# A change to a kernel

A Trainium2 kernel in Tile for eight cores. Each change is traced through the code before it is run; then its result is given, and at the end why.

## The inputs

From the reference program:

~~~python
D_MODEL = 1024
BATCH = 1
SEQ = 256
DEPTH = 1
D_MIX = 2 * D_MODEL
D_SSD = D_MIX // 2
D_SC = D_MIX - D_SSD
SSD_HEADDIM = 64
SSD_HEADS = D_SSD // SSD_HEADDIM
SSD_GROUPS = 4
SSD_HPG = SSD_HEADS // SSD_GROUPS
SSD_STATE = 128
SSD_CONV = 4
D_XBC = D_SSD + 2 * SSD_GROUPS * SSD_STATE
CHUNK = 128
SC_GROUPS = 16
SC_CONV = 3
N_META = 16
META_PAD = CHUNK - N_META
IN_COLS = D_SSD + D_XBC + SSD_HEADS + 3 * D_SC
N_EXPERT_GROUPS = 4
EXPERTS_PER_GROUP = 4
N_EXPERTS = N_EXPERT_GROUPS * EXPERTS_PER_GROUP
TOP_K = 2
D_EXPERT = 512
EPS = 1e-6
kernel_name = "hymba_ssd_shortconv_hier_moe_block"
_drawn_inputs = setup_float32
def setup_float32(seed: int = 0) -> dict:
    key = jax.random.key(0)
    ks = jax.random.split(key, 24)
    f32 = jnp.float32
    nrm = lambda k, shp, s: (jax.random.normal(k, shp, f32) * s)
    dt0 = jnp.exp(jax.random.uniform(ks[6], (DEPTH, SSD_HEADS), f32, np.log(1e-3), np.log(1e-1)))
    return {
        "x": jax.random.normal(ks[0], (BATCH, SEQ, D_MODEL), f32),
        "meta_tokens": nrm(ks[1], (N_META, D_MODEL), 1.0),
        "norm_mix": 1.0 + nrm(ks[2], (DEPTH, D_MODEL), 0.02),
        "w_in": nrm(ks[3], (DEPTH, D_MODEL, IN_COLS), D_MODEL ** -0.5),
        "ssd_conv_w": nrm(ks[4], (DEPTH, SSD_CONV, D_XBC), SSD_CONV ** -0.5),
        "ssd_conv_b": nrm(ks[5], (DEPTH, D_XBC), 0.02),
        "dt_bias": dt0 + jnp.log(-jnp.expm1(-dt0)),
        "A_log": jnp.log(jax.random.uniform(ks[7], (DEPTH, SSD_HEADS), f32, 1.0, 16.0)),
        "D_skip": 1.0 + nrm(ks[8], (DEPTH, SSD_HEADS), 0.1),
        "ssd_norm": 1.0 + nrm(ks[9], (DEPTH, D_SSD), 0.02),
        "sc_conv_w": nrm(ks[10], (DEPTH, SC_CONV, D_SC), SC_CONV ** -0.5),
        "sc_norm": 1.0 + nrm(ks[11], (DEPTH, D_SC), 0.02),
        "w_out": nrm(ks[12], (DEPTH, D_MIX, D_MODEL), D_MIX ** -0.5),
        "norm_ffn": 1.0 + nrm(ks[13], (DEPTH, D_MODEL), 0.02),
        "router_group_w": nrm(ks[14], (DEPTH, D_MODEL, N_EXPERT_GROUPS), D_MODEL ** -0.5),
        "router_group_b": nrm(ks[15], (DEPTH, N_EXPERT_GROUPS), 0.01),
        "router_expert_w": nrm(ks[16], (DEPTH, D_MODEL, N_EXPERTS), D_MODEL ** -0.5),
        "router_expert_b": nrm(ks[17], (DEPTH, N_EXPERTS), 0.01),
        "expert_w_gate": nrm(ks[18], (DEPTH, N_EXPERTS, D_MODEL, D_EXPERT), D_MODEL ** -0.5),
        "expert_w_up": nrm(ks[19], (DEPTH, N_EXPERTS, D_MODEL, D_EXPERT), D_MODEL ** -0.5),
        "expert_w_down": nrm(ks[20], (DEPTH, N_EXPERTS, D_EXPERT, D_MODEL), D_EXPERT ** -0.5),
        "norm_final": 1.0 + nrm(ks[21], (D_MODEL,), 0.02),
    }
def setup_float32(seed=0):
    import zlib
    import numpy as np
    out = dict(_drawn_inputs(seed))
    spreads = {}
    factors = {'ssd_conv_b': 2.734,
     'ssd_norm': 2.791,
     'sc_norm': 4.348,
     'norm_ffn': 3.066,
     'router_group_b': 64.0,
     'router_expert_b': 6.744,
     'norm_final': 7.586}
    for name, (base, spread) in spreads.items():
        noise = np.random.default_rng([zlib.crc32(name.encode()), seed]).standard_normal(out[name].shape)
        drawn = base * np.exp(spread * noise) if base else spread * noise
        out[name] = __import__('jax').numpy.asarray(drawn.astype(out[name].dtype))
    for name, factor in factors.items():
        out[name] = (out[name] * factor).astype(out[name].dtype)
    return out
def setup_inputs():
    return {k: jnp.asarray(v).astype(jnp.bfloat16) for k, v in setup_float32(0).items()}
~~~

## The kernel

This version passes the check below. Parts that the changes do not touch are left out, as marked.

~~~python
import numpy as np
import ml_dtypes
import concourse.bass as bass
from concourse import mybir
F32 = mybir.dt.float32
BF = mybir.dt.bfloat16
I32 = mybir.dt.int32
AF = mybir.ActivationFunctionType
OP = mybir.AluOpType
AX = mybir.AxisListType
EPS = 1e-6
DEPTH = 4
def input_shard_spec():
    e = (None, ("core_a", "core_b", "hbm"), None, None)
    return {"expert_w_gate": e, "expert_w_up": e, "expert_w_down": e}
def _consts():
    p = np.arange(128)
    ident = np.eye(128, dtype=np.float32)
    triu = (p[:, None] <= p[None, :]).astype(np.float32)
    iota1 = np.broadcast_to(np.arange(1, 65, dtype=np.float32), (128, 64))
    kmask = np.zeros((128, 3, 2), np.float32)
    kmask[:16, 0] = 0.125
# ... lines 23 to 26 left out
    lim = np.where(p[:, None] <= p[None, :], 0.0, -1e30)
# ... lines 28 to 34 left out
def kernel(tc, ins, outs):
    nc = tc.nc
    V, S, G, T, SP = nc.vector, nc.scalar, nc.gpsimd, nc.tensor, nc.sync
# ... lines 38 to 47 left out
    ):
        _n = [0]
        def ps(shape, dt=F32):
            _n[0] += 1
            return pp.tile(shape, dt, name=f"ps{_n[0]}", tag="ps")
        def st(shape, dt, name):
            return sb.tile(shape, dt, name=name)
        wk = st([128, 512], BF, "wk")
        V.memset(wk[:], 0.0)
        wkp = pw.tile([128, 512], F32, name="wkp")
        def keep_warm(n):
            for _ in range(n):
                T.matmul(wkp[:], wk[:, 0:128], wk[:], start=True, stop=True)
        keep_warm(5)
        pid = nc.partition_id([mybir.EngineType.SP, mybir.EngineType.Pool, mybir.EngineType.DVE])
        grp = pid // 2
        xin, w_in = ins["x"], ins["w_in"]
        xn = st([128, 2, 1024], BF, "xn")
        mt = st([16, 1024], BF, "mt")
        nm = st([8, 128], BF, "nm")
        cf = st([128, 262], F32, "cf")
        cb = st([128, 704], BF, "cb")
        onesf = st([128, 128], F32, "onesf")
        V.memset(onesf[:], 1.0)
        mhalf = st([128, 8], F32, "mhalf")
        V.memset(mhalf[:], -0.5)
        ssq = st([128, 3], F32, "ssq")
        V.memset(ssq[:], 1.0)
        warm = st([128, 1], F32, "warm")
        S.dma_start(out=cb[:, 0:128], in_=cb_dram[:, 0:128])
        S.dma_start(out=nm[:], in_=ins["norm_mix"][0].rearrange("(r c) -> r c", c=128))
# ... lines 79 to 81 left out
        S.dma_start(out=mt[:], in_=ins["meta_tokens"][:, :])
        S.dma_start(out=cf[:], in_=cf_dram[:, :])
        S.dma_start(out=cb[:, 128:704], in_=cb_dram[:, 128:704])
        wz = st([128, 8, 130], BF, "wz")
        wB, wC, wX, wc, wh, wb = (st([128, 8, 128], BF, "w" + c) for c in ("B", "C", "X", "c", "h", "b"))
        def wcol(off, n):
            return w_in[0, :, bass.ds(off, n)].rearrange("(k p) c -> p k c", p=128)
        SP.dma_start(out=wz[:, :, 0:128], in_=wcol(pid * 128, 128))
# ... lines 90 to 95 left out
        SP.dma_start(out=wb[:], in_=wcol(3088 + pid * 128, 128))
        def bc(ap, n):
            return ap.partition_broadcast(n)
        prow = st([26, 128], BF, "prow")
        S.dma_start(out=prow[18:26, :], in_=ins["norm_ffn"][0].rearrange("(r c) -> r c", c=128))
# ... lines 101 to 106 left out
        G.dma_start(out=dtb[:], in_=bc(ins["dt_bias"][0, bass.ds(pid * 2, 2)], 128))
        G.dma_start(out=alog[:], in_=bc(ins["A_log"][0, bass.ds(pid * 2, 2)], 128))
# ... lines 109 to 111 left out
        G.dma_start(out=prow[15:18, :], in_=ins["sc_conv_w"][0, :, bass.ds(pid * 128, 128)])
        G.dma_start(out=dsk[:], in_=bc(ins["D_skip"][0, bass.ds(pid * 2, 2)], 128))
        G.dma_start(out=gsc[:], in_=bc(ins["sc_norm"][0, bass.ds(pid * 128, 128)], 128))
        G.dma_start(out=gss[:], in_=bc(ins["ssd_norm"][0, bass.ds(pid * 128, 128)], 128))
        xo = st([32, 1024], BF, "xo")
        wr = st([128, 8, 20], BF, "wr")
        rbias = st([32, 20], BF, "rbias")
        gfin = st([32, 1024], BF, "gfin")
# ... lines 120 to 122 left out
        def load(o, i):
            ins_ = SP.dma_start(out=o, in_=i).ins
            if len(stream) >= DEPTH:
                tc.add_manual_dep(
                    ins_, stream[-DEPTH],
                    mybir.DependencyInfo(mybir.DependencyClass.Sync, mybir.DependencyReason.DATA),
                    reason="bounded queue of weight loads",
                )
            stream.append(ins_.name)
        def load_wo(lo, hi):
            for k in range(lo, hi):
                load(wo[:, k, :], wov[:, k, :])
# ... lines 135 to 153 left out
        identf, triu, iota1 = cf[:, 0:128], cf[:, 128:256], cb[:, 640:704]
        kmask = cf[:, 256:262].rearrange("p (a b) -> p a b", b=2)
        ident, striu, onesb, lim = cb[:, 0:128], cb[:, 128:256], cb[:, 256:384], cb[:, 384:512]
# ... lines 157 to 159 left out
        U = st([128, 2, 1024], BF, "U")
# ... lines 161 to 164 left out
            replica_groups=[list(range(8))],
            shared_outs=[r0[:], r1[:], U[:], cw_all[:], r3[0][:], r3[1][:], r4[:]],
            sems=7,
        ) as cc:
            sems = cc.sems
            junk = st([128, 1024], BF, "junk")
            junk2 = junk
            gmp = ps([128, 8], BF)
            T.transpose(gmp[:], nm[:], ident[0:8, 0:8])
            gm = st([128, 8], F32, "gm")
            V.tensor_copy(gm[:], gmp[:])
            V.scalar_tensor_tensor(
                out=junk2[0:16, :], in0=mt[:], scalar=1.0, in1=mt[:], op0=OP.mult, op1=OP.mult,
                accum_out=ssq[0:16, 0:1],
            )
            S.activation(junk, xn[:, 0, :], AF.Square, accum_out=ssq[:, 1:2])
            uh = st([128, 8, 272], BF, "uh")
            ul = st([128, 8, 272], BF, "ul")
            mg = st([128, 8, 16], F32, "mg")
            for k0 in (0, 2, 4, 6):
                tp = ps([128, 2, 256], BF)
                for b in range(2):
                    for k in range(2):
                        T.transpose(
                            tp[:, k, b * 128 : b * 128 + 128], xn[:, b, (k0 + k) * 128 : (k0 + k) * 128 + 128], ident,
                        )
                for k in range(2):
                    S.activation(uh[:, k0 + k, 16:272], tp[:, k, :], AF.Copy, scale=gm[:, k0 + k : k0 + k + 1])
                for k in range(2):
                    V.scalar_tensor_tensor(
                        out=ul[:, k0 + k, 16:272], in0=tp[:, k, :], scalar=gm[:, k0 + k : k0 + k + 1],
                        in1=uh[:, k0 + k, 16:272], op0=OP.mult, op1=OP.subtract,
                    )
            mp = ps([128, 8, 16], BF)
            for k in range(8):
                T.transpose(mp[:, k, :], mt[:, k * 128 : k * 128 + 128], ident[0:16, 0:16])
            V.tensor_tensor(out=mg[:], in0=mp[:], in1=gm[:, 0:8].unsqueeze(2).to_broadcast([128, 8, 16]), op=OP.mult)
            V.tensor_copy(uh[:, :, 0:16], mg[:])
            V.tensor_tensor(out=ul[:, :, 0:16], in0=mg[:], in1=uh[:, :, 0:16], op=OP.subtract)
            S.activation(junk, xn[:, 1, :], AF.Square, accum_out=ssq[:, 2:3])
            rr = st([128, 3], F32, "rr")
            rh = st([128, 3], F32, "rh")
            V.tensor_scalar(out=ssq[:], in0=ssq[:], scalar1=1.0 / 1024, scalar2=EPS, op0=OP.mult, op1=OP.add)
            G.tensor_tensor(out=rr[:], in0=ssq[:], in1=mhalf[:, 0:3], op=OP.pow)
            G.tensor_scalar(out=rh[:], in0=rr[:], scalar1=0.5, scalar2=None, op0=OP.mult)
            zP = [ps([128, 130]) for _ in range(2)]
            for k in range(8):
                for b in range(2):
                    for i, u in enumerate((uh, ul)):
                        T.matmul(
                            zP[b][:], u[:, k, 16 + b * 128 : 144 + b * 128], wz[:, k, :],
                            start=(k == 0 and i == 0), stop=(k == 7 and i == 1),
                        )
            dtm = ps([128, 2])
            for k in range(8):
                for i, u in enumerate((uh, ul)):
                    T.matmul(
                        dtm[:], u[:, k, 0:128], wz[:, k, 128:130],
                        start=(k == 0 and i == 0), stop=(k == 7 and i == 1),
                    )
            pcp = ps([128, 26], BF)
# ... lines 226 to 237 left out
            sct = [pc[:, 15 + j : 16 + j] for j in range(3)]
            def proj(w):
                p = ps([128, 272])
                for k in range(8):
                    for i, u in enumerate((uh, ul)):
                        T.matmul(p[:], w[:, k, :], u[:, k, :], start=(k == 0 and i == 0), stop=(k == 7 and i == 1))
                return p
# ... lines 245 to 252 left out
            rb2 = st([128, 272], F32, "rb2")
            def conv_scale(i, p):
                V.tensor_tensor(out=v[i][:, 3:275], in0=p[:], in1=rb[:], op=OP.mult)
            def conv_first(i):
                V.tensor_scalar(out=acc[i][:], in0=v[i][:, 3:275], scalar1=taps[i][3], scalar2=cbi[i], op0=OP.mult, op1=OP.add)
            def conv_tap(i, j):
                V.scalar_tensor_tensor(
                    out=acc[i][:], in0=v[i][:, j : j + 272], scalar=taps[i][j], in1=acc[i][:], op0=OP.mult, op1=OP.add,
                )
            def conv_tanh(i):
                S.activation(th[i][:], acc[i][:], AF.Tanh, scale=0.5)
            def silu2(i):
                V.scalar_tensor_tensor(out=xbc[i][:], in0=th[i][:], scalar=1.0, in1=acc[i][:], op0=OP.add, op1=OP.mult)
            dtv = st([128, 3, 2], F32, "dtv")
# ... lines 267 to 281 left out
            V.scalar_tensor_tensor(out=sp1[:], in0=dtv[:], scalar=-1.0, in1=dtv[:], op0=OP.mult, op1=OP.min)
            S.activation(sp1[:], sp1[:], AF.Exp)
            S.activation(rb[:], rbp[:], AF.Copy)
            for b in range(2):
                S.activation(zt[:, b, :], zP[b][:, 0:128], AF.Tanh, scale=rh[:, 1 + b : 2 + b])
            S.activation(sp2[:], sp1[:], AF.Ln, bias=1.0)
            for b in range(2):
                S.activation(zs[:, b, :], zP[b][:, 0:128], AF.Copy, scale=rh[:, 1 + b : 2 + b])
            S.activation(warm[:], onesf[:, 0:1], AF.Exp)
            G.tensor_tensor(out=rb2[:], in0=rb[:], in1=rb[:], op=OP.mult)
            G.tensor_tensor(out=sz[:], in0=zt[:], in1=zs[:], op=OP.mult)
            G.tensor_tensor(out=sz[:], in0=sz[:], in1=zs[:], op=OP.add)
            D2 = st([128, 2], F32, "D2")
            G.tensor_scalar(out=D2[:], in0=dsk[:], scalar1=0.5, scalar2=None, op0=OP.mult)
            pB = proj(wB)
            pC = proj(wC)
            conv_scale(0, pB)
            V.scalar_tensor_tensor(out=dtk[:], in0=dtv[:], scalar=0.0, in1=sp2[:], op0=OP.max, op1=OP.add)
            conv_first(0)
            V.tensor_tensor(out=dtk[:], in0=dtk[:], in1=kmask, op=OP.mult)
            conv_tap(0, 2)
            V.tensor_tensor(out=dA[:], in0=dtk[:], in1=negA[:].unsqueeze(1).to_broadcast([128, 3, 2]), op=OP.mult)
            conv_tap(0, 1)
            conv_tap(0, 0)
            conv_tanh(0)
            cs = ps([128, 12])
            dA6 = dA[:].rearrange("p a b -> p (a b)")
            T.matmul(cs[:, 0:6], triu, dA6, start=True, stop=True)
            T.matmul(cs[:, 6:12], onesf[:], dA6, start=True, stop=True)
            ar = ps([128, 2, 256])
            ard = ps([128, 2, 256])
            for dst in (ar, ard):
                for h in range(2):
                    for kt in (1, 2):
                        sl = slice((kt - 1) * 128, kt * 128)
                        T.matmul(
                            dst[:, h, sl], dA[:, kt, h : h + 1].to_broadcast([128, 128]), triu,
                            start=True, stop=(dst is ar),
                        )
                        if dst is ard:
                            T.matmul(dst[:, h, sl], ident, lim, start=False, stop=True)
            pX = proj(wX)
            ncs = st([128, 12], F32, "ncs")
            dd = st([128, 3, 2], F32, "dd")
            de = st([128, 2], F32, "de")
            conv_scale(1, pC)
            V.tensor_scalar(out=ncs[:], in0=cs[:], scalar1=-1.0, scalar2=None, op0=OP.mult)
            conv_first(1)
            V.tensor_tensor(out=dd[:].rearrange("p a b -> p (a b)"), in0=ncs[:, 0:6], in1=ncs[:, 6:12], op=OP.subtract)
            conv_tap(1, 2)
            V.tensor_tensor(out=de[:], in0=dd[:, 0, :], in1=ncs[:, 8:10], op=OP.subtract)
            conv_tap(1, 1)
            silu2(0)
            conv_tap(1, 0)
            L = st([128, 2, 640], F32, "L")
            def decay(h):
                S.activation(L[:, h, 0:128], ard[:, h, 0:128], AF.Exp, bias=ncs[:, 2 + h : 3 + h])
                S.activation(L[:, h, 128:256], ar[:, h, 128:256], AF.Exp, bias=dd[:, 1, h : h + 1])
                S.activation(L[:, h, 256:384], ard[:, h, 128:256], AF.Exp, bias=ncs[:, 4 + h : 5 + h])
                S.activation(L[:, h, 384:512], ar[:, h, 0:128], AF.Exp, bias=dd[:, 0, h : h + 1])
                S.activation(L[:, h, 512:640], ar[:, h, 128:256], AF.Exp, bias=de[:, h : h + 1])
            decay(0)
            conv_tanh(1)
            pcc = proj(wc)
            vc = st([128, 272], F32, "vc")
            conv_scale(2, pX)
            conv_first(2)
            silu2(1)
            conv_tap(2, 2)
            V.tensor_tensor(out=vc[:], in0=pcc[:], in1=rb2[:], op=OP.mult)
            conv_tap(2, 1)
            conv_tap(2, 0)
            decay(1)
            conv_tanh(2)
            cb1 = ps([128, 384])
            cb2 = ps([128, 256])
            T.matmul(cb1[:, 0:256], B2[:, 16:144], C2[:, 16:272], start=True, stop=True)
            T.matmul(cb1[:, 256:384], B2[:, 144:272], C2[:, 144:272], start=True, stop=True)
            T.matmul(cb2[:], B2[:, 0:128], C2[:, 16:272], start=True, stop=True)
            phh = proj(wh)
            M = st([128, 2, 640], F32, "M")
            V.tensor_tensor(out=M[:, :, 0:384], in0=cb1[:].unsqueeze(1).to_broadcast([128, 2, 384]), in1=L[:, :, 0:384], op=OP.mult)
            silu2(2)
            V.tensor_tensor(out=M[:, :, 384:640], in0=cb2[:].unsqueeze(1).to_broadcast([128, 2, 256]), in1=L[:, :, 384:640], op=OP.mult)
            xtp = ps([128, 3, 128])
            for kt, c0 in enumerate((0, 16, 144)):
                T.transpose(xtp[:, kt, :], X2[:, c0 : c0 + 128], identf)
            xdt = st([128, 3, 128], F32, "xdt")
            xD = st([128, 2, 128], F32, "xD")
            for h in range(2):
                hs = slice(h * 64, h * 64 + 64)
                S.activation(xD[:, :, hs], xtp[:, 1:3, hs], AF.Copy, scale=D2[:, h : h + 1])
                for kt in range(3):
                    S.activation(xdt[:, kt, hs], xtp[:, kt, hs], AF.Copy, scale=dtk[:, kt, h : h + 1])
            bP = ps([128, 2, 128])
            for b in range(2):
                for k in range(8):
                    for i, u in enumerate((uh, ul)):
                        T.matmul(
                            bP[:, b, :], u[:, k, 16 + b * 128 : 144 + b * 128], wb[:, k, :],
                            start=(k == 0 and i == 0), stop=(k == 7 and i == 1),
                        )
            V.tensor_tensor(out=vc[:], in0=vc[:], in1=phh[:], op=OP.mult)
            sv = st([128, 256], F32, "sv")
            V.tensor_scalar(out=sv[:], in0=vc[:, 16:272], scalar1=sct[2], scalar2=None, op0=OP.mult)
            for j in (1, 0):
                V.scalar_tensor_tensor(out=sv[:], in0=vc[:, 14 + j : 270 + j], scalar=sct[j], in1=sv[:], op0=OP.mult, op1=OP.add)
            bs = st([128, 2, 128], F32, "bs")
            for b in range(2):
                S.activation(bs[:, b, :], bP[:, b, :], AF.Copy, scale=rr[:, 1 + b : 2 + b])
            yp = ps([128, 2, 128])
            for qt in range(2):
                T.matmul(yp[:, qt, :], identf, xD[:, qt, :], start=(qt == 0), stop=False, skip_group_check=True)
            for h in range(2):
                for qt, blks in enumerate((((0, 1), (384, 0)), ((128, 1), (256, 2), (512, 0)))):
                    for i, (o, kt) in enumerate(blks):
                        T.matmul(
                            yp[:, qt, h * 64 : h * 64 + 64], M[:, h, o : o + 128], xdt[:, kt, h * 64 : h * 64 + 64],
                            start=False, stop=(i == len(blks) - 1), skip_group_check=True,
                        )
            svp = ps([128, 2, 128])
            for b in range(2):
                T.transpose(svp[:, b, :], sv[:, b * 128 : b * 128 + 128], identf)
            y1 = st([128, 2, 128], F32, "y1")
            s1 = st([128, 2, 129], F32, "s1")
            V.tensor_tensor(out=y1[:], in0=yp[:], in1=sz[:], op=OP.mult)
            for b in range(2):
                S.activation(junk[:, 0:128], y1[:, b, :], AF.Square, accum_out=s1[:, b, 128:129])
            V.tensor_tensor(out=s1[:, :, 0:128], in0=y1[:], in1=gss[:].unsqueeze(1).to_broadcast([128, 2, 128]), op=OP.mult)
            n1 = cc.remote_dma_broadcast_einops(r1[:], s1[:], remote_sem=sems[1], rearrange="R (S a) b f -> S (b a) R f", sizes={"a": 16})
            cc.wait_inc(sems[1], n1, acquire=[r1[:]])
# ... lines 413 to 415 left out
            s0 = st([128, 2, 128], F32, "s0")
            V.tensor_tensor(out=ysc[:], in0=svp[:], in1=bs[:], op=OP.mult)
            S.activation(ysq[:], ysc[:].rearrange("p b c -> p (b c)"), AF.Square)
            V.tensor_reduce(out=s4[:], in_=ysq[:].rearrange("p (g c) -> p g c", c=64), axis=AX.X, op=OP.add)
            V.tensor_scalar(out=s4[:], in0=s4[:], scalar1=1.0 / 64, scalar2=EPS, op0=OP.mult, op1=OP.add)
            V.tensor_tensor(out=ysc[:], in0=ysc[:], in1=gsc[:].unsqueeze(1).to_broadcast([128, 2, 128]), op=OP.mult)
            G.tensor_tensor(out=s4[:], in0=s4[:], in1=mhalf[:, 0:4], op=OP.pow)
            V.tensor_tensor(
                out=s0[:].rearrange("p b (g c) -> p (b g) c", c=64), in0=ysc[:].rearrange("p b (g c) -> p (b g) c", c=64),
                in1=s4[:].unsqueeze(2).to_broadcast([128, 4, 64]), op=OP.mult,
            )
            n0 = cc.remote_dma_broadcast_einops(r0[:], s0[:], remote_sem=sems[0], rearrange="R (S a) b f -> S (b a) R f", sizes={"a": 16})
            cc.wait_inc(sems[0], n0, acquire=[r0[:]])
            wrf = st([128, 8, 20], F32, "wrf")
            V.tensor_copy(wrf[:], wr[:])
            gf32 = gfin
            V.tensor_scalar(out=gf32[:], in0=gfin[:], scalar1=32.0, scalar2=None, op0=OP.mult)
            hp = [ps([128, 4, 64]) for _ in range(2)]
            for m in range(8):
                T.matmul(
                    hp[m // 4][:, m % 4, :], xo[:, m * 128 : m * 128 + 128], iz, start=(m % 4 == 0), stop=False,
                    skip_group_check=True,
                )
            yT = st([128, 16, 64], BF, "yT")
            def wout(k, m, last=False):
                T.matmul(
                    hp[m // 4][:, m % 4, :], wo[:, k, m * 128 : m * 128 + 128], yT[:, k, :],
                    start=False, stop=last, skip_group_check=True,
                )
            keep_warm(10)
            st4 = st([32, 4], F32, "st4")
            r1v = r1[:].rearrange("p (g e) f -> p g e f", e=2)
            V.tensor_tensor(out=st4[:], in0=r1v[:, :, 0, 128], in1=r1v[:, :, 1, 128], op=OP.add)
            V.tensor_scalar(out=st4[:], in0=st4[:], scalar1=1.0 / 256, scalar2=EPS, op0=OP.mult, op1=OP.add)
            G.tensor_tensor(out=st4[:], in0=st4[:], in1=mhalf[0:32, 0:4], op=OP.pow)
            dg = st([32, 4, 32], F32, "dg")
            V.tensor_tensor(
                out=dg[:], in0=identf[0:32, 0:32].unsqueeze(1).to_broadcast([32, 4, 32]),
                in1=st4[:].unsqueeze(2).to_broadcast([32, 4, 32]), op=OP.mult,
            )
            sdp = ps([128, 8, 32])
            for r in range(8):
                T.transpose(sdp[:, r, :], r1[:, r, 0:128], identf[0:32, 0:32])
            keep_warm(4)
            rgp = ps([128, 4, 32])
            T.matmul(rgp[:], onesf[0:32, :], dg[:].rearrange("p g t -> p (g t)"), start=True, stop=True)
            rgb = st([128, 4, 32], F32, "rgb")
            S.activation(rgb[:], rgp[:], AF.Copy)
            scp = ps([128, 8, 32])
            for r in range(8):
                T.transpose(scp[:, r, :], r0[:, r, :], identf[0:32, 0:32])
            yn = st([128, 8, 32], F32, "yn")
            V.tensor_tensor(
                out=yn[:].rearrange("p (g e) t -> p g e t", e=2), in0=sdp[:].rearrange("p (g e) t -> p g e t", e=2),
                in1=rgb[:].unsqueeze(2).to_broadcast([128, 4, 2, 32]), op=OP.mult,
            )
            S.activation(yT[:, 0:8, 0:32], yn[:], AF.Copy)
            V.tensor_tensor(out=yT[:, 0:8, 32:64], in0=yn[:], in1=yT[:, 0:8, 0:32], op=OP.subtract)
            S.activation(yT[:, 8:16, 0:32], scp[:], AF.Copy)
            V.tensor_tensor(out=yT[:, 8:16, 32:64], in0=scp[:], in1=yT[:, 8:16, 0:32], op=OP.subtract)
            for k in range(8):
                for m in range(8):
                    wout(k, m)
            for m in range(8):
                for k in range(8, 16):
                    wout(k, m, k == 15 and m % 4 == 3)
            hT = st([128, 8, 32], F32, "hT")
            hg = st([128, 8, 32], F32, "hg")
            hsq = st([128, 8, 32], F32, "hsq")
            for i in range(2):
                sl = slice(4 * i, 4 * i + 4)
                V.tensor_reduce(out=hT[:, sl], in_=hp[i][:].rearrange("p m (s t) -> p m t s", s=2), axis=AX.X, op=OP.add)
                S.activation(hsq[:, sl], hT[:, sl], AF.Square)
                V.tensor_tensor(
                    out=hg[:, sl], in0=hT[:, sl], in1=pc[:, 18 + 4 * i : 22 + 4 * i].unsqueeze(2).to_broadcast([128, 4, 32]),
                    op=OP.mult,
                )
# ... lines 493 to 529 left out
            cmb = st([32, 16], F32, "cmb")
            V.scalar_tensor_tensor(out=cmb[:], in0=em[:], scalar=t8[:, 1:2], in1=eex[:], op0=OP.is_ge, op1=OP.mult, accum_out=esum[:])
            V.tensor_tensor(out=esum[:], in0=esum[:], in1=gsum[:], op=OP.mult)
            V.reciprocal(esum[:], esum[:])
            V.tensor_scalar(out=s2w[:], in0=cmb[:], scalar1=esum[:], scalar2=None, op0=OP.mult)
            n2 = cc.remote_dma_broadcast_einops(U[:], s2[:], remote_sem=sems[2], repeat="R (b a) f -> S (R a) b f", sizes={"a": 16})
            cc.wait_inc(sems[2], n2, acquire=[U[:]])
            n5 = cc.remote_dma_broadcast_einops(cw_all[:], s2w[:], remote_sem=sems[5], repeat="R (b a) f -> S (R a) b f", sizes={"a": 16})
            cc.wait_inc(sems[5], n5, acquire=[cw_all[:]])
            hn = st([32, 1024], BF, "hn")
            for i in range(2):
                hnp = ps([32, 512])
                for m in range(4):
                    T.transpose(hnp[:, m * 128 : m * 128 + 128], hT[:, 4 * i + m, :], identf)
                S.activation(hn[:, i * 512 : i * 512 + 512], hnp[:], AF.Copy)
            keep_warm(6)
            sel = cw_all[:, :, bass.ds(pid * 2, 2)]
            msk = st([128, 2, 2], BF, "msk")
            V.tensor_scalar(out=msk[:], in0=sel, scalar1=0.0, scalar2=None, op0=OP.is_gt)
            pos = ps([128, 4])
            mskf = msk[:].rearrange("p b e -> p (b e)")
            T.matmul(pos[:], striu, mskf, start=True, stop=False, skip_group_check=True)
            T.matmul(pos[:, 2:4], onesb, msk[:, 0, :], start=False, stop=True, skip_group_check=True)
            posm = st([128, 4], F32, "posm")
            V.scalar_tensor_tensor(out=posm[:], in0=pos[:], scalar=1.0, in1=mskf, op0=OP.add, op1=OP.mult)
            P = st([128, 2, 128], BF, "P")
            Pw = st([128, 2, 128], BF, "Pw")
            for b in range(2):
                for e in range(2):
                    j = 2 * b + e
                    V.tensor_scalar(out=P[:, b, e * 64 : e * 64 + 64], in0=iota1, scalar1=posm[:, j : j + 1], scalar2=None, op0=OP.is_equal)
            Xg = st([128, 8, 128], BF, "Xg")
            for i in range(4):
                xp = ps([128, 2, 128])
                for m in range(2):
                    for b in range(2):
                        T.matmul(
                            xp[:, m, :], U[:, b, (2 * i + m) * 128 : (2 * i + m) * 128 + 128], P[:, b, :],
                            start=(b == 0), stop=(b == 1),
                        )
                if i % 2 == 0:
                    S.activation(Xg[:, 2 * i : 2 * i + 2, :], xp[:], AF.Copy)
                else:
                    V.tensor_copy(Xg[:, 2 * i : 2 * i + 2, :], xp[:])
            selw = st([128, 2, 2], F32, "selw")
            V.tensor_scalar(out=selw[:], in0=sel, scalar1=0.5, scalar2=None, op0=OP.mult)
            selwf = selw[:].rearrange("p b e -> p (b e)")
            for b in range(2):
# ... lines 578 to 583 left out
            Sc = st([128, 2, 128], BF, "Sc")
            def scatter_matrix():
                spp = ps([128, 2, 128], BF)
                for b in range(2):
                    T.transpose(spp[:, b, :], Pw[:, b, :], ident)
                V.tensor_copy(Sc[:], spp[:])
            H = st([128, 2, 4, 64], BF, "H")
# ... lines 591 to 606 left out
            Y = st([128, 1024], BF, "Y")
# ... lines 608 to 623 left out
            for c in range(2):
                for b in range(2):
                    op_ = ps([128, 512])
                    T.matmul(op_[:], Sc[:, b, :], Y[:, c * 512 : c * 512 + 512], start=True, stop=True)
                    if b == 0:
                        S.activation(s3c[c][:, b, :], op_[:], AF.Copy)
                    else:
                        V.tensor_copy(s3c[c][:, b, :], op_[:])
            for c in range(2):
                n3 = cc.remote_dma_broadcast_einops(
                    r3[c][:], s3c[c][:], remote_sem=sems[(3, 6)[c]], rearrange="R (S a) b f -> S (R a) b f", sizes={"a": 16}
                )
                cc.wait_inc(sems[(3, 6)[c]], n3, acquire=[r3[c][:]])
            keep_warm(8)
            fsq = st([32, 2], F32, "fsq")
            ft = xo
            for c in range(2):
                for b in range(2):
                    T.matmul(fp[c][:], selb[:, b * 32 : b * 32 + 32], r3[c][:, b, :], start=False, stop=(b == 1))
            def sq(c):
                S.activation(junk[0:32, 0:512], fp[c][:], AF.Square, accum_out=fsq[:, c : c + 1])
            def scaled(c):
                V.tensor_tensor(out=ft[:, c * 512 : c * 512 + 512], in0=fp[c][:], in1=gf32[:, c * 512 : c * 512 + 512], op=OP.mult)
            sq(0)
            scaled(1)
            sq(1)
            scaled(0)
            fr = st([32, 1], F32, "fr")
            V.tensor_scalar(out=fr[:], in0=fsq[:, 0:1], scalar1=fsq[:, 1:2], scalar2=1024.0 * EPS, op0=OP.add, op1=OP.add)
            G.tensor_tensor(out=fr[:], in0=fr[:], in1=mhalf[0:32, 0:1], op=OP.pow)
            s4o = s2
            V.tensor_scalar(out=s4o[:], in0=ft[:], scalar1=fr[:], scalar2=None, op0=OP.mult)
            n4 = cc.remote_dma_broadcast_einops(r4[:], s4o[:], remote_sem=sems[4], repeat="R (b a) f -> S (R a) b f", sizes={"a": 16})
            cc.wait_inc(sems[4], n4, acquire=[r4[:]])
            for b in range(2):
                (SP, S)[b].dma_start(out=out[0, b * 128 : b * 128 + 128, :], in_=r4[:, b, :])
~~~

## The check

Each version is built for the chip and then run in the instruction-level simulator with its race detector on. The run must end, and the outputs must be finite and agree with the reference within bounds. A version can fail by a data race, a semaphore race, a deadlock, NaN or inf, wrong values, a read of memory that it has not written, or a refusal by the build. The simulator fills memory that was never written with NaN and refuses most reads of bytes that still belong to an earlier tile. Tile gives a tile its slot at its first write; tiles of one tag take their slots in the order in which the code first writes them, while other ready work may be reordered; a deadlock over slots is found when the kernel is built.

## Change 1, to the kernel above

~~~diff
--- before.py
+++ after.py
@@ -58,7 +58,7 @@
         def keep_warm(n):
             for _ in range(n):
                 T.matmul(wkp[:], wk[:, 0:128], wk[:], start=True, stop=True)
-        keep_warm(5)
+        keep_warm(7)
         pid = nc.partition_id([mybir.EngineType.SP, mybir.EngineType.Pool, mybir.EngineType.DVE])
         grp = pid // 2
         xin, w_in = ins["x"], ins["w_in"]
@@ -168,16 +168,22 @@
         ) as cc:
             sems = cc.sems
             junk = st([128, 1024], BF, "junk")
-            junk2 = junk
+            Xg = st([128, 8, 128], BF, "Xg")
+            junk2 = Xg[:].rearrange("p k t -> p (k t)")
             gmp = ps([128, 8], BF)
             T.transpose(gmp[:], nm[:], ident[0:8, 0:8])
             gm = st([128, 8], F32, "gm")
             V.tensor_copy(gm[:], gmp[:])
             V.scalar_tensor_tensor(
-                out=junk2[0:16, :], in0=mt[:], scalar=1.0, in1=mt[:], op0=OP.mult, op1=OP.mult,
-                accum_out=ssq[0:16, 0:1],
+                out=junk2, in0=xn[:, 1, :], scalar=1.0, in1=xn[:, 1, :], op0=OP.mult, op1=OP.mult,
+                accum_out=ssq[:, 2:3],
             )
-            S.activation(junk, xn[:, 0, :], AF.Square, accum_out=ssq[:, 1:2])
+            S.activation(junk[:], xn[:, 0, :], AF.Square, accum_out=ssq[:, 1:2])
+            rr = st([128, 3], F32, "rr")
+            rh = st([128, 3], F32, "rh")
+            V.tensor_scalar(out=ssq[:, 1:3], in0=ssq[:, 1:3], scalar1=1.0 / 1024, scalar2=EPS, op0=OP.mult, op1=OP.add)
+            G.tensor_tensor(out=rr[:, 1:3], in0=ssq[:, 1:3], in1=mhalf[:, 0:2], op=OP.pow)
+            G.tensor_scalar(out=rh[:, 1:3], in0=rr[:, 1:3], scalar1=0.5, scalar2=None, op0=OP.mult)
             uh = st([128, 8, 272], BF, "uh")
             ul = st([128, 8, 272], BF, "ul")
             mg = st([128, 8, 16], F32, "mg")
@@ -201,12 +207,9 @@
             V.tensor_tensor(out=mg[:], in0=mp[:], in1=gm[:, 0:8].unsqueeze(2).to_broadcast([128, 8, 16]), op=OP.mult)
             V.tensor_copy(uh[:, :, 0:16], mg[:])
             V.tensor_tensor(out=ul[:, :, 0:16], in0=mg[:], in1=uh[:, :, 0:16], op=OP.subtract)
-            S.activation(junk, xn[:, 1, :], AF.Square, accum_out=ssq[:, 2:3])
-            rr = st([128, 3], F32, "rr")
-            rh = st([128, 3], F32, "rh")
-            V.tensor_scalar(out=ssq[:], in0=ssq[:], scalar1=1.0 / 1024, scalar2=EPS, op0=OP.mult, op1=OP.add)
-            G.tensor_tensor(out=rr[:], in0=ssq[:], in1=mhalf[:, 0:3], op=OP.pow)
-            G.tensor_scalar(out=rh[:], in0=rr[:], scalar1=0.5, scalar2=None, op0=OP.mult)
+            S.activation(junk[0:16, :], mt[:], AF.Square, accum_out=ssq[0:16, 0:1])
+            V.tensor_scalar(out=ssq[:, 0:1], in0=ssq[:, 0:1], scalar1=1.0 / 1024, scalar2=EPS, op0=OP.mult, op1=OP.add)
+            G.tensor_tensor(out=rr[:, 0:1], in0=ssq[:, 0:1], in1=mhalf[:, 0:1], op=OP.pow)
             zP = [ps([128, 130]) for _ in range(2)]
             for k in range(8):
                 for b in range(2):
@@ -293,6 +296,7 @@
             G.tensor_tensor(out=sz[:], in0=sz[:], in1=zs[:], op=OP.add)
             D2 = st([128, 2], F32, "D2")
             G.tensor_scalar(out=D2[:], in0=dsk[:], scalar1=0.5, scalar2=None, op0=OP.mult)
+            wrf = st([128, 8, 20], F32, "wrf")
             pB = proj(wB)
             pC = proj(wC)
             conv_scale(0, pB)
@@ -304,91 +308,81 @@
             conv_tap(0, 1)
             conv_tap(0, 0)
             conv_tanh(0)
+            pX = proj(wX)
             cs = ps([128, 12])
             dA6 = dA[:].rearrange("p a b -> p (a b)")
             T.matmul(cs[:, 0:6], triu, dA6, start=True, stop=True)
             T.matmul(cs[:, 6:12], onesf[:], dA6, start=True, stop=True)
             ar = ps([128, 2, 256])
-            ard = ps([128, 2, 256])
-            for dst in (ar, ard):
-                for h in range(2):
-                    for kt in (1, 2):
-                        sl = slice((kt - 1) * 128, kt * 128)
-                        T.matmul(
-                            dst[:, h, sl], dA[:, kt, h : h + 1].to_broadcast([128, 128]), triu,
-                            start=True, stop=(dst is ar),
-                        )
-                        if dst is ard:
-                            T.matmul(dst[:, h, sl], ident, lim, start=False, stop=True)
-            pX = proj(wX)
+            for h in range(2):
+                for kt in (1, 2):
+                    T.matmul(
+                        ar[:, h, (kt - 1) * 128 : kt * 128], dA[:, kt, h : h + 1].to_broadcast([128, 128]), triu,
+                        start=(h == 0 and kt == 1), stop=True, skip_group_check=True,
+                    )
             ncs = st([128, 12], F32, "ncs")
             dd = st([128, 3, 2], F32, "dd")
             de = st([128, 2], F32, "de")
+            L = st([128, 2, 640], F32, "L")
             conv_scale(1, pC)
+            conv_first(1)
+            silu2(0)
+            conv_tap(1, 2)
+            conv_tap(1, 1)
+            conv_tap(1, 0)
+            conv_tanh(1)
+            conv_scale(2, pX)
             V.tensor_scalar(out=ncs[:], in0=cs[:], scalar1=-1.0, scalar2=None, op0=OP.mult)
-            conv_first(1)
+            conv_first(2)
             V.tensor_tensor(out=dd[:].rearrange("p a b -> p (a b)"), in0=ncs[:, 0:6], in1=ncs[:, 6:12], op=OP.subtract)
-            conv_tap(1, 2)
+            conv_tap(2, 2)
             V.tensor_tensor(out=de[:], in0=dd[:, 0, :], in1=ncs[:, 8:10], op=OP.subtract)
-            conv_tap(1, 1)
-            silu2(0)
-            conv_tap(1, 0)
-            L = st([128, 2, 640], F32, "L")
-            def decay(h):
-                S.activation(L[:, h, 0:128], ard[:, h, 0:128], AF.Exp, bias=ncs[:, 2 + h : 3 + h])
+            silu2(1)
+            conv_tap(2, 1)
+            conv_tap(2, 0)
+            for h in range(2):
                 S.activation(L[:, h, 128:256], ar[:, h, 128:256], AF.Exp, bias=dd[:, 1, h : h + 1])
-                S.activation(L[:, h, 256:384], ard[:, h, 128:256], AF.Exp, bias=ncs[:, 4 + h : 5 + h])
                 S.activation(L[:, h, 384:512], ar[:, h, 0:128], AF.Exp, bias=dd[:, 0, h : h + 1])
                 S.activation(L[:, h, 512:640], ar[:, h, 128:256], AF.Exp, bias=de[:, h : h + 1])
-            decay(0)
-            conv_tanh(1)
+            conv_tanh(2)
             pcc = proj(wc)
+            for h in range(2):
+                for kt in range(2):
+                    T.matmul(
+                        ar[:, h, kt * 128 : kt * 128 + 128], ident, lim, start=False, stop=True, skip_group_check=True
+                    )
             vc = st([128, 272], F32, "vc")
-            conv_scale(2, pX)
-            conv_first(2)
-            silu2(1)
-            conv_tap(2, 2)
-            V.tensor_tensor(out=vc[:], in0=pcc[:], in1=rb2[:], op=OP.mult)
-            conv_tap(2, 1)
-            conv_tap(2, 0)
-            decay(1)
-            conv_tanh(2)
+            for h in range(2):
+                S.activation(L[:, h, 0:128], ar[:, h, 0:128], AF.Exp, bias=ncs[:, 2 + h : 3 + h])
+                S.activation(L[:, h, 256:384], ar[:, h, 128:256], AF.Exp, bias=ncs[:, 4 + h : 5 + h])
             cb1 = ps([128, 384])
             cb2 = ps([128, 256])
             T.matmul(cb1[:, 0:256], B2[:, 16:144], C2[:, 16:272], start=True, stop=True)
             T.matmul(cb1[:, 256:384], B2[:, 144:272], C2[:, 144:272], start=True, stop=True)
             T.matmul(cb2[:], B2[:, 0:128], C2[:, 16:272], start=True, stop=True)
             phh = proj(wh)
+            silu2(2)
+            V.tensor_tensor(out=vc[:], in0=pcc[:], in1=rb2[:], op=OP.mult)
             M = st([128, 2, 640], F32, "M")
             V.tensor_tensor(out=M[:, :, 0:384], in0=cb1[:].unsqueeze(1).to_broadcast([128, 2, 384]), in1=L[:, :, 0:384], op=OP.mult)
-            silu2(2)
             V.tensor_tensor(out=M[:, :, 384:640], in0=cb2[:].unsqueeze(1).to_broadcast([128, 2, 256]), in1=L[:, :, 384:640], op=OP.mult)
             xtp = ps([128, 3, 128])
             for kt, c0 in enumerate((0, 16, 144)):
                 T.transpose(xtp[:, kt, :], X2[:, c0 : c0 + 128], identf)
             xdt = st([128, 3, 128], F32, "xdt")
             xD = st([128, 2, 128], F32, "xD")
+            V.tensor_tensor(
+                out=xdt[:].rearrange("p a (h c) -> p a h c", c=64), in0=xtp[:].rearrange("p a (h c) -> p a h c", c=64),
+                in1=dtk[:].unsqueeze(3).to_broadcast([128, 3, 2, 64]), op=OP.mult,
+            )
             for h in range(2):
                 hs = slice(h * 64, h * 64 + 64)
                 S.activation(xD[:, :, hs], xtp[:, 1:3, hs], AF.Copy, scale=D2[:, h : h + 1])
-                for kt in range(3):
-                    S.activation(xdt[:, kt, hs], xtp[:, kt, hs], AF.Copy, scale=dtk[:, kt, h : h + 1])
-            bP = ps([128, 2, 128])
-            for b in range(2):
-                for k in range(8):
-                    for i, u in enumerate((uh, ul)):
-                        T.matmul(
-                            bP[:, b, :], u[:, k, 16 + b * 128 : 144 + b * 128], wb[:, k, :],
-                            start=(k == 0 and i == 0), stop=(k == 7 and i == 1),
-                        )
             V.tensor_tensor(out=vc[:], in0=vc[:], in1=phh[:], op=OP.mult)
             sv = st([128, 256], F32, "sv")
             V.tensor_scalar(out=sv[:], in0=vc[:, 16:272], scalar1=sct[2], scalar2=None, op0=OP.mult)
             for j in (1, 0):
                 V.scalar_tensor_tensor(out=sv[:], in0=vc[:, 14 + j : 270 + j], scalar=sct[j], in1=sv[:], op0=OP.mult, op1=OP.add)
-            bs = st([128, 2, 128], F32, "bs")
-            for b in range(2):
-                S.activation(bs[:, b, :], bP[:, b, :], AF.Copy, scale=rr[:, 1 + b : 2 + b])
             yp = ps([128, 2, 128])
             for qt in range(2):
                 T.matmul(yp[:, qt, :], identf, xD[:, qt, :], start=(qt == 0), stop=False, skip_group_check=True)
@@ -399,6 +393,17 @@
                             yp[:, qt, h * 64 : h * 64 + 64], M[:, h, o : o + 128], xdt[:, kt, h * 64 : h * 64 + 64],
                             start=False, stop=(i == len(blks) - 1), skip_group_check=True,
                         )
+            bP = ps([128, 2, 128])
+            for b in range(2):
+                for k in range(8):
+                    for i, u in enumerate((uh, ul)):
+                        T.matmul(
+                            bP[:, b, :], u[:, k, 16 + b * 128 : 144 + b * 128], wb[:, k, :],
+                            start=(k == 0 and i == 0), stop=(k == 7 and i == 1),
+                        )
+            bs = st([128, 2, 128], F32, "bs")
+            for b in range(2):
+                S.activation(bs[:, b, :], bP[:, b, :], AF.Copy, scale=rr[:, 1 + b : 2 + b])
             svp = ps([128, 2, 128])
             for b in range(2):
                 T.transpose(svp[:, b, :], sv[:, b * 128 : b * 128 + 128], identf)
@@ -426,10 +431,7 @@
             )
             n0 = cc.remote_dma_broadcast_einops(r0[:], s0[:], remote_sem=sems[0], rearrange="R (S a) b f -> S (b a) R f", sizes={"a": 16})
             cc.wait_inc(sems[0], n0, acquire=[r0[:]])
-            wrf = st([128, 8, 20], F32, "wrf")
-            V.tensor_copy(wrf[:], wr[:])
             gf32 = gfin
-            V.tensor_scalar(out=gf32[:], in0=gfin[:], scalar1=32.0, scalar2=None, op0=OP.mult)
             hp = [ps([128, 4, 64]) for _ in range(2)]
             for m in range(8):
                 T.matmul(
@@ -442,12 +444,16 @@
                     hp[m // 4][:, m % 4, :], wo[:, k, m * 128 : m * 128 + 128], yT[:, k, :],
                     start=False, stop=last, skip_group_check=True,
                 )
-            keep_warm(10)
+            S.activation(warm[:], onesf[:, 0:1], AF.Sqrt)
+            G.tensor_copy(wrf[:], wr[:])
+            G.tensor_scalar(out=gf32[:], in0=gfin[:], scalar1=32.0, scalar2=None, op0=OP.mult)
+            keep_warm(12)
             st4 = st([32, 4], F32, "st4")
             r1v = r1[:].rearrange("p (g e) f -> p g e f", e=2)
             V.tensor_tensor(out=st4[:], in0=r1v[:, :, 0, 128], in1=r1v[:, :, 1, 128], op=OP.add)
             V.tensor_scalar(out=st4[:], in0=st4[:], scalar1=1.0 / 256, scalar2=EPS, op0=OP.mult, op1=OP.add)
-            G.tensor_tensor(out=st4[:], in0=st4[:], in1=mhalf[0:32, 0:4], op=OP.pow)
+            S.activation(st4[:], st4[:], AF.Sqrt)
+            V.reciprocal(st4[:], st4[:])
             dg = st([32, 4, 32], F32, "dg")
             V.tensor_tensor(
                 out=dg[:], in0=identf[0:32, 0:32].unsqueeze(1).to_broadcast([32, 4, 32]),
@@ -456,7 +462,7 @@
             sdp = ps([128, 8, 32])
             for r in range(8):
                 T.transpose(sdp[:, r, :], r1[:, r, 0:128], identf[0:32, 0:32])
-            keep_warm(4)
+            keep_warm(3)
             rgp = ps([128, 4, 32])
             T.matmul(rgp[:], onesf[0:32, :], dg[:].rearrange("p g t -> p (g t)"), start=True, stop=True)
             rgb = st([128, 4, 32], F32, "rgb")
@@ -472,7 +478,9 @@
             S.activation(yT[:, 0:8, 0:32], yn[:], AF.Copy)
             V.tensor_tensor(out=yT[:, 0:8, 32:64], in0=yn[:], in1=yT[:, 0:8, 0:32], op=OP.subtract)
             S.activation(yT[:, 8:16, 0:32], scp[:], AF.Copy)
+            S.activation(warm[:], onesf[:, 0:1], AF.Exp)
             V.tensor_tensor(out=yT[:, 8:16, 32:64], in0=scp[:], in1=yT[:, 8:16, 0:32], op=OP.subtract)
+            keep_warm(4)
             for k in range(8):
                 for m in range(8):
                     wout(k, m)
@@ -542,7 +550,7 @@
                 for m in range(4):
                     T.transpose(hnp[:, m * 128 : m * 128 + 128], hT[:, 4 * i + m, :], identf)
                 S.activation(hn[:, i * 512 : i * 512 + 512], hnp[:], AF.Copy)
-            keep_warm(6)
+            keep_warm(11)
             sel = cw_all[:, :, bass.ds(pid * 2, 2)]
             msk = st([128, 2, 2], BF, "msk")
             V.tensor_scalar(out=msk[:], in0=sel, scalar1=0.0, scalar2=None, op0=OP.is_gt)
@@ -558,7 +566,6 @@
                 for e in range(2):
                     j = 2 * b + e
                     V.tensor_scalar(out=P[:, b, e * 64 : e * 64 + 64], in0=iota1, scalar1=posm[:, j : j + 1], scalar2=None, op0=OP.is_equal)
-            Xg = st([128, 8, 128], BF, "Xg")
             for i in range(4):
                 xp = ps([128, 2, 128])
                 for m in range(2):
@@ -634,7 +641,8 @@
                     r3[c][:], s3c[c][:], remote_sem=sems[(3, 6)[c]], rearrange="R (S a) b f -> S (R a) b f", sizes={"a": 16}
                 )
                 cc.wait_inc(sems[(3, 6)[c]], n3, acquire=[r3[c][:]])
-            keep_warm(8)
+            S.activation(warm[:], onesf[:, 0:1], AF.Sqrt)
+            keep_warm(9)
             fsq = st([32, 2], F32, "fsq")
             ft = xo
             for c in range(2):
@@ -650,7 +658,8 @@
             scaled(0)
             fr = st([32, 1], F32, "fr")
             V.tensor_scalar(out=fr[:], in0=fsq[:, 0:1], scalar1=fsq[:, 1:2], scalar2=1024.0 * EPS, op0=OP.add, op1=OP.add)
-            G.tensor_tensor(out=fr[:], in0=fr[:], in1=mhalf[0:32, 0:1], op=OP.pow)
+            S.activation(fr[:], fr[:], AF.Sqrt)
+            V.reciprocal(fr[:], fr[:])
             s4o = s2
             V.tensor_scalar(out=s4o[:], in0=ft[:], scalar1=fr[:], scalar2=None, op0=OP.mult)
             n4 = cc.remote_dma_broadcast_einops(r4[:], s4o[:], remote_sem=sems[4], repeat="R (b a) f -> S (R a) b f", sizes={"a": 16})
~~~

### Trace

1. The hunks in order.
 - `keep_warm(5)` becomes 7: bank of `wkp`.
 - Norm hunk: `junk2` becomes a view of `Xg`; VectorE squares `xn[:, 1, :]` into `ssq[:, 2:3]`; `rr`, `rh` columns 1:3 are formed early.
 - After the transposes: ScalarE squares `mt`; column 0 of `ssq` and `rr` is formed there; the full-width trio is deleted.
 - `wrf` is declared earlier.
 - SSD hunk: `pX` moves before `cs`; `ard` is removed and `ar` later receives `lim`; convolutions, exponentials and the `vc` multiply are reordered; `xdt` becomes one VectorE multiply; `bP`, `bs` move after `yp`.
 - `wrf` and `gf32` work moves to GpSimd; warm Sqrt/Exp activations are added.
 - `st4` and `fr` use Sqrt and reciprocal.
 - Other `keep_warm` counts change, one call is new; the late `Xg` declaration goes.

2. `keep_warm` writes `wkp[:]`, [128, 512] F32, exactly 2048 bytes, one bank of pool `pw`. Every trip has `start=True` and no printed line reads `wkp`. The new call before `wout` falls while `hp` is accumulating; could its clear hit `hp`? The Trainium skill's PSUM page limits the clear to the bank written, and `hp` tiles come from `pp`, so the two live tiles are in different banks. Counts alone change nothing else.

3. `junk2 = Xg[:].rearrange("p k t -> p (k t)")` is 8*128 = 1024 BF elements, matching `xn[:, 1, :]`. Does the scratch spoil the later real use? `Xg` is overwritten by i = 0..3, each writing k = 2i..2i+1, so all eight slices are replaced before an expert matmul can want them. The declaration moved, so it is still one tile under one name, and Tile orders the rewrite after the scratch write. `junk[:]` against `junk` is the same full access.

4. `ssq` by column: memset to 1.0, then column 2 from VectorE's `accum_out`, column 1 from ScalarE's. `ssq[:, 1:3]` is scaled and offset, then `rr[:, 1:3]` uses `mhalf[:, 0:2]`, shape [128, 2] against [128, 2]. Later, rows 0:16 of column 0 come from `mt`; rows 16..127 still hold 1.0, so `rr[:, 0:1]` is finite everywhere. No column is scaled twice: 1:3 once, 0:1 once.

5. Is a column lost? `rh[:, 0:1]` is no longer written. The printed readers are `scale=rh[:, 1 + b : 2 + b]`, b = 0, 1, that is columns 1 and 2. The lines around `dtv` and `rb` are left out, so a column-0 read there cannot be settled; the printed code shows none. Each column of `rr` is written ahead of every printed reader of it.

6. `ar` is [128, 2, 256] F32, 2048 bytes, one bank. The first trip, h=0 kt=1, has `start=True`; trips (0,2), (1,1), (1,2) have `start=False`. Do the latter add to old contents? The skill's PSUM page says the first clears the bits of the whole bank over the quadrants written, here all four; a later write onto clear bits overwrites. The four slices are disjoint: 0:128, 128:256, 256:384, 384:512. Each gets a clean value and sets its bits.

7. Then `ident, lim` with `start=False` touches the same four slices; bits are set, so `lim` is added, giving the old `ard`. The unmasked reads are L 128:256, 384:512 and 512:640 for both h, traced before these matmuls; the masked reads, L 0:128 and 256:384, are traced after. Could a masked add pass an unmasked read? The reads are ScalarE and the add is TensorE on the same tile, a write-after-read that Tile tracks and orders. Does a `stop=True` before the add matter? The skill's PSUM page says `last_mm` has no effect on the bits. All five blocks of `L` are filled per h, with the same bias columns as before: `dd[:, 1]`, `dd[:, 0]`, `de`, `ncs` 2+h and 4+h. Unmasked entries add 0.0; masked ones become about -1e30 and exponentiate to 0, as the removed tile did.

8. Slots of tag `ps`. The pool size is not printed. New first-write order: pB, pC, pX, cs, ar, pcc, cb1, cb2, phh, xtp, yp, bP, svp, hp, hp. One bank goes to `wkp`, so at most seven remain. Taking seven: cb2 needs pB (freed by `conv_scale(0)`), phh needs pC, xtp needs pX (`conv_scale(2)`), yp needs cs (`ncs`), bP needs ar (the last masked exponential) or pcc (the `vc` multiply), whichever is freed first, svp needs the other, the hp pair needs cb1 and cb2 (`M`).

9. Does any release wait on a later matmul? `ar` waits for the lim matmuls, which precede cb1 on TensorE and wait only for exponentials fed by `ncs`, `dd`, `de`. Those need cs and VectorE work on pC and pX, all earlier. The `vc` multiply with pcc now follows `silu2(2)`, which needs `conv_tanh(2)`, fed by pX; nothing there needs svp. `M` needs `L` and cb1, cb2, both before phh. The chain has no back edge, and one fewer tile is requested than before. With fewer slots, six for instance, xtp would wait for cs, and yp and bP for ar and pcc, in whichever order those are freed: still earlier work.

10. `xdt`: out and in0 view [128, 3, 2, 64]; in1 is `dtk[:].unsqueeze(3)` broadcast to the same. `dtk` is multiplied by `kmask` of [128, 3, 2], so the shape fits, and element (kt, h) scales columns h*64..h*64+63, as the removed loop did. One input is PSUM, the other SBUF, which the VectorE rule allows. Does the pattern have too many dimensions? It has partition plus three free dimensions, within three 3-D patterns. VectorE and ScalarE both read the `xtp` bank; Tile serializes a same-bank pair of engines within a tensor, so no collision.

11. `bP` moved behind `yp`: its b=0 group ends before b=1 clears the bank, and b=0 is not accumulated again. `bs` is written before `ysc` reads it. `yp` itself is unchanged and `xD`, `xdt`, `M` are all written first.

12. GpSimd takes `tensor_copy(wrf, wr)` and `tensor_scalar` in place on `gfin`: all SBUF, so no operand of that engine is in PSUM. `wrf` is filled before the router section in code order, and `scaled` reads `gf32` much later. The loads of `wr` and `gfin` are left out, but a read after their DMA writes is ordered by Tile.

13. `st4` after +EPS is positive; Sqrt then reciprocal equals pow -0.5. `fr` likewise, with 1024*EPS added. Is the accuracy at risk? The skill's ScalarE page measures sqrt at most 58 ULP on [1,2), far below bf16 grain, and recommends Sqrt with VectorE's reciprocal over `Rsqrt`. The in-place pairs cross engines and are ordered by Tile. `warm` is written from `onesf`, 1.0, giving finite results that no printed line consumes. Table loads are placed ahead of activations that need them, so Sqrt does not run on the Exp set.

14. No semaphore index, remote DMA or `wait_inc` changes; the reads of `r1`, `r0`, `r3` remain behind their acquires. No place failed. The riskiest new access is the late `lim` accumulation into `ar`; the single `start=(h == 0 and kt == 1)` plus Tile's ordering of it after the unmasked exponentials closes it. The remainder of doubt is the unprinted readers of `rh` column 0 and the unprinted pool size. The forecast is a pass.

Verdict before the run: it passes the check (chance of passing: 87 in 100).

### Result

The version passed the check.

## Why change 1 passed

A near version produced NaN or inf:

~~~text
concourse.bass_interp.WorkerFailure: Worker process crashed during simulation: 1 (exit code 1), 3 (exit code 1), 5 (exit code 1), 6 (exit code 1), 7 (exit code 1), 8 (exit code 1)
Worker 1 raised bass_rust.NonfiniteError: dt.float32@ps16_474_set:[[512, 128], [1, 128]]_acted has 55 nonfinite elements, 0.335693359375%
(The other workers' errors are in this exception's `raised`, and on stderr.)
~~~

From that version to this one:

~~~diff
--- before.py
+++ after.py
@@ -319,5 +319,5 @@
                     T.matmul(
                         ar[:, h, (kt - 1) * 128 : kt * 128], dA[:, kt, h : h + 1].to_broadcast([128, 128]), triu,
-                        start=True, stop=True,
+                        start=(h == 0 and kt == 1), stop=True, skip_group_check=True,
                     )
             ncs = st([128, 12], F32, "ncs")
~~~

The change folds the removed `ard` into `ar`. Four matmuls fill the slices 0:128, 128:256, 256:384 and 384:512 of one 2048-byte bank; after the unmasked exponentials, `ident, lim` is added with `start=False`. That add needs every slice's written bits still set. `start=(h == 0 and kt == 1)` ensures it: one clear, then three writes that overwrite clear columns and set their bits. The rule, from the Trainium skill's PSUM page, is that a first matmul clears the bits of the whole bank, not only its own slice.

The near version differs only in `start=True` (and the group-check flag). Its last clear leaves bits set for `h=1, kt=2` alone, so `lim` replaces the sums in the other three slices. An allowed entry then holds 0, and the exponential sees only `bias=ncs`, which is minus a negative sum: large and positive. The message shows an activation with 55 nonfinite elements of 128 × 128, 0.3357%, on a tile with rows of 512; `ar` is the likely one. 55 is 10+9+…+1, the allowed triangle of ten last partitions, which fits this reading.

The old kernel cleared each `ard` slice and added `lim` to it at once, and never added to `ar`.

The trace in hindsight. The forecast was right. Steps 6 and 7 decided it: one clear, four disjoint slices with bits set, then `lim` added after the unmasked reads; step 14 named the single `start` as the closing line, and the near run confirms its weight. Step 5 left open an unprinted reader of `rh` column 0, and step 8 an unprinted pool size; the pass shows that neither makes this version fail the check, though it does not print those lines. Step 12 rested in part on left-out loads of `wr` and `gfin`. Nothing here was run on a chip.

To carry over. When a later `start=False` matmul is to add to several slices of one PSUM bank, check that no `start=True` to another slice came after a slice's own write, since each one clears the whole bank's bits over the quadrants written.
